# A change to a kernel

A Trainium2 kernel in Tile. Each change is traced through the code before it is run; then its result is given, and at the end why.

## The inputs

From the reference program:

~~~python
D_MODEL = 1024
BATCH = 1
SEQ = 1024
DEPTH = 2
GRID_W = 64
CTX_LEN = 256
N_MIXERS = 4
EPS = 1e-6
ROPE_THETA = 10000.0
Q_BLOCK = 128
FNET_GROUPS = 8
FNET_GROUP_DIM = D_MODEL // FNET_GROUPS
DIFF_HEAD_DIM = 64
DIFF_HEADS = D_MODEL // (2 * DIFF_HEAD_DIM)
HGRN_EXPAND = 128
HGRN_HEADS = D_MODEL // HGRN_EXPAND
HGRN_HEAD_V = D_MODEL // HGRN_HEADS
HGRN_FORGET_DIM = HGRN_HEADS * HGRN_EXPAND
HGRN_CHUNK = 64
GQA_HEAD_DIM = 128
GQA_Q_HEADS = D_MODEL // GQA_HEAD_DIM
GQA_KV_HEADS = 2
GQA_GROUP = GQA_Q_HEADS // GQA_KV_HEADS
D_FF = -(-8 * D_MODEL // (3 * 256)) * 256
N_FNET_LAYERS = len(range(0, DEPTH, N_MIXERS))
N_DIFF_LAYERS = len(range(1, DEPTH, N_MIXERS))
N_HGRN_LAYERS = len(range(2, DEPTH, N_MIXERS))
N_GQA_LAYERS = len(range(3, DEPTH, N_MIXERS))
kernel_name = 'hybrid_interleaved_dit_trunk'
_drawn_inputs = setup_inputs
def setup_inputs(seed: int = 0) -> dict:
    key = jax.random.key(seed)
    ks = iter(jax.random.split(key, 32))
    D = D_MODEL
    def nrm(shape, scale):
        return jax.random.normal(next(ks), shape, jnp.float32) * scale
    def gain(shape):
        return 1.0 + nrm(shape, 0.05)
    return {
        'x': nrm((BATCH, SEQ, D), 1.0),
        'c': nrm((BATCH, D), 1.0),
        'ctx': nrm((BATCH, CTX_LEN, D), 1.0),
        'c_ctx': nrm((D,), 1.0),
        'w_ada': nrm((DEPTH, D, 6 * D), 0.5 * D ** -0.5),
        'b_ada': nrm((DEPTH, 6 * D), 0.02),
        'norm_gain': gain((DEPTH, 2, D)),
        'ffn_w_in': nrm((DEPTH, D, 2 * D_FF), D ** -0.5),
        'ffn_w_out': nrm((DEPTH, D_FF, D), D_FF ** -0.5),
        'fnet_w_out': nrm((N_FNET_LAYERS, D, D), D ** -0.5),
        'fnet_b_out': nrm((N_FNET_LAYERS, D), 0.02),
        'diff_w_in': nrm((N_DIFF_LAYERS, D, 3 * D), D ** -0.5),
        'diff_q_gain': gain((N_DIFF_LAYERS, 2, DIFF_HEAD_DIM)),
        'diff_k_gain': gain((N_DIFF_LAYERS, 2, DIFF_HEAD_DIM)),
        'diff_lambda': nrm((N_DIFF_LAYERS, 4, DIFF_HEAD_DIM), 0.1),
        'diff_subln_gain': gain((N_DIFF_LAYERS, 2 * DIFF_HEAD_DIM)),
        'diff_w_out': nrm((N_DIFF_LAYERS, D, D), D ** -0.5),
        'hgrn_w_in': nrm((N_HGRN_LAYERS, D, 5 * D), D ** -0.5),
        'hgrn_lower_bound': nrm((2, DEPTH, HGRN_FORGET_DIM), 1.0),
        'hgrn_norm_gain': gain((N_HGRN_LAYERS, HGRN_HEAD_V)),
        'hgrn_w_out': nrm((N_HGRN_LAYERS, D, D), D ** -0.5),
        'gqa_w_in': nrm((N_GQA_LAYERS, D, (GQA_Q_HEADS + 2 * GQA_KV_HEADS) * GQA_HEAD_DIM), D ** -0.5),
        'gqa_q_gain': gain((N_GQA_LAYERS, GQA_HEAD_DIM)),
        'gqa_k_gain': gain((N_GQA_LAYERS, GQA_HEAD_DIM)),
        'gqa_w_out': nrm((N_GQA_LAYERS, D, D), D ** -0.5),
    }
def setup_inputs(seed=0):
    import zlib
    import numpy as np
    out = dict(_drawn_inputs(seed))
    spreads = {}
    factors = {'fnet_b_out': 8.0,
     'diff_q_gain': 8.0,
     'diff_k_gain': 8.0,
     'diff_lambda': 4.231,
     'diff_subln_gain': 5.649}
    for name, (base, spread) in spreads.items():
        noise = np.random.default_rng([zlib.crc32(name.encode()), seed]).standard_normal(out[name].shape)
        drawn = base * np.exp(spread * noise) if base else spread * noise
        out[name] = __import__('jax').numpy.asarray(drawn.astype(out[name].dtype))
    for name, factor in factors.items():
        out[name] = (out[name] * factor).astype(out[name].dtype)
    return out
~~~

## The kernel

This version passes the check below. Parts that the changes do not touch are left out, as marked.

~~~python
import math
from contextlib import ExitStack
import numpy as np
import concourse.bass as bass
import concourse.tile as tile
from concourse import mybir
from concourse.masks import make_identity
F32 = mybir.dt.float32
F32R = mybir.dt.float32r
BF16 = mybir.dt.bfloat16
I32 = mybir.dt.int32
AF = mybir.ActivationFunctionType
ALU = mybir.AluOpType
AX = mybir.AxisListType
PSUM = bass.MemoryType.PSUM
DRAM = bass.MemoryType.DRAM
P = 128
D = 1024
NC = D // P
L = 1024
LC = 256
T = L + LC
DFF = 2816
NF = DFF // P
H = 8
HD = 64
EPS = 1e-6
LAM_INIT = 0.8 - 0.6 * math.exp(-0.3)
TGS = [(0, 512, 0), (512, 512, 0), (1024, 256, 1)]
def trunk(tc, a, dbg=None, stop=99):
    nc = tc.nc
    V, S, G, PE = nc.vector, nc.scalar, nc.gpsimd, nc.tensor
    es = ExitStack()
    cst = es.enter_context(tc.tile_pool(name="cst", bufs=1))
    dram = es.enter_context(tc.tile_pool(name="scratch", bufs=1, space=DRAM))
    def r32(ap):
        return ap.bitcast(F32)
    def mm3(out, wh, wl, mh, ml, start, stop):
        PE.matmul(out, wh, mh, start=start, stop=False)
        PE.matmul(out, wh, ml, start=False, stop=False)
        PE.matmul(out, wl, mh, start=False, stop=stop)
    def split(hl, src, lo_eng=None):
        S.activation(out=hl[:, 0], in_=src, func=AF.Copy)
        (lo_eng or V).tensor_tensor(out=hl[:, 1], in0=src, in1=r32(hl[:, 0]), op=ALU.subtract)
    def rsqrt_ops(y, v, t, steps=3):
        yi = y.bitcast(I32)
        V.tensor_scalar(yi, v.bitcast(I32), 1, None, op0=ALU.logical_shift_right)
# ... lines 48 to 50 left out
        for _ in range(steps):
# ... lines 52 to 68 left out
    def later(n, fn):
        pend.append([n, fn])
    def tick(n=1):
        for _ in range(n):
# ... lines 73 to 80 left out
    def flush():
        while pend:
# ... lines 83 to 90 stand in the diff
    ps = main.enter_context(tc.tile_pool(name="ps", bufs=8, space=PSUM, reuse_waits="tile"))
    wp = main.enter_context(tc.tile_pool(name="wp", bufs=8))
    sp = main.enter_context(tc.tile_pool(name="sp", bufs=4))
    up = main.enter_context(tc.tile_pool(name="up", bufs=1))
    turn = [0]
    def unit(k, dtype=F32R):
        return up.tile([P, 2, 512], dtype, name=f"un{k}", bufs=1)
    def bank():
        return ps.tile([P, 512], F32, name="ps")
    def u4():
        turn[0] += 1
        return unit((2, 3, 4, 16, 17)[turn[0] % 5])
    def u4a():
        return u4() if up5 is None else up5.tile([P, 2, 512], F32R, name="u4a", bufs=8)
    up5 = None
    def u2():
# ... lines 107 to 118 stand in the diff
            nc.sync.dma_start(raw, src)
# ... lines 120 to 125 stand in the diff
    fm = ph1.enter_context(tc.tile_pool(name="fm", bufs=1, side="right"))
    mo = fm.tile([P, 2, 4, 512], F32R, name="mo")
    me = fm.tile([P, 2, 2, 512], F32R, name="me")
    mc = fm.tile([P, 2, 2, 256], F32R, name="mc")
    cs = cst.tile([P, 2, P], F32, name="cs")
    PAIRS = (0, 2, 1, 3)
    xs_ = {}
    for n, i in enumerate(PAIRS):
        for h in range(2):
            xs_[i, h] = wbig("x0")
            nc.sync.dma_start(xs_[i, h], xl[(i + 4 * h) * P:(i + 4 * h + 1) * P, :])
        G.dma_start(mo[:, :, i], a["dfto"][:, i * P:(i + 1) * P, :].rearrange("s p k -> p s k"))
# ... lines 138 to 143 stand in the diff
    nc.sync.dma_start(rows1[8:16, :], a["c_ctx"].rearrange("(k p) -> k p", p=P))
    nc.sync.dma_start(rows1[16:112, :], a["b_ada"].rearrange("l (k p) -> (l k) p", p=P))
    nc.sync.dma_start(rows2[0:32, :], a["norm_gain"].rearrange("l m (k p) -> (l m k) p", p=P))
# ... lines 147 to 153 stand in the diff
    subln = vec[:, 152:153]
    mods = [cst.tile([P, 2, 48], F32, name=f"mods{l}") for l in range(2)]
    def vectors():
        pv = bank()
        PE.transpose(out=pv[:, 0:112], in_=rows1, identity=ident[:112, :112])
        PE.transpose(out=pv[:, 112:153], in_=rows2, identity=ident[:41, :41])
# ... lines 160 to 183 stand in the diff
        accs = {c: abuf(c) if abuf else wp.tile([P, 512], F32, name=f"acc{c}", bufs=1) for c in conds}
        ws = {}
        def araw(name):
            return wp.tile([P, 512], F32, name=name, tag="araw", bufs=2)
# ... lines 188 to 191 left out
        def fin():
            for c in conds:
                pt = bank()
                for j in range(4):
                    PE.transpose(out=pt[:, j * P:(j + 1) * P], in_=accs[c][:, j * P:(j + 1) * P], identity=ident)
                dst = mods[l][:, c, blk * 4:blk * 4 + 4]
                V.tensor_reduce(out=dst, in_=pt.rearrange("p (j d) -> p j d", j=4), axis=AX.X, op=ALU.add)
                V.tensor_tensor(out=dst, in0=dst, in1=bada[l][:, blk * 4:blk * 4 + 4], op=ALU.add)
        for ch in range(ahead):
            load(ch)
        for ch in range(NC):
# ... lines 203 to 221 left out
    def ada_chain(l, blks, dve=(), done=None):
        late = []
        def finish():
            blk, fin = late.pop()
            fin()
            if done:
                done(blk)
        for blk, conds, *kw in blks:
            n = 0
            for fin in ada_steps(l, blk, conds, dve, **(kw[0] if kw else {})):
                if fin:
                    late.append((blk, fin))
                    break
                n += 1
                if late and n == 5:
                    finish()
                yield True
            else:
                if done:
                    done(blk)
        while late:
            for _ in range(3):
                yield True
            finish()
    def pump(g, n):
        for _ in range(n):
            if next(g, "end") == "end":
                return
    def mod(l, c, kind):
        return mods[l][:, c, kind * 8:kind * 8 + 8]
    def amul(l, c, which):
        t = cst.tile([P, NC], F32, name=f"amul{l}{c}{which}")
        V.scalar_tensor_tensor(out=t, in0=mod(l, c, 1 + 3 * which), scalar=1.0, in1=gain[l][which],
                               op0=ALU.add, op1=ALU.mult)
        return t
    fds = {dh: [unit(8 * dh + k) for k in range(8)] for dh in range(2)}
    xcs = []
    for i in range(2):
        x = unit(16 + i, F32).rearrange("p s d -> p (s d)")
        nc.sync.dma_start(x, xc[i * P:(i + 1) * P, :])
# ... lines 262 to 274 stand in the diff
        ss = rs[nm]
        V.tensor_scalar(ss[:, 0], ss[:, 0], 1.0 / D, EPS, op0=ALU.mult, op1=ALU.add)
        yield
        yield from rsqrt_ops(ss[:, 1], ss[:, 0], ss[:, 2])
# ... lines 279 to 282 left out
        S.activation(out=xb, in_=xb, func=AF.Copy, scale=r[:, 1:2])
# ... lines 284 to 286 left out
        V.tensor_tensor(out=f, in0=xa, in1=xb, op=ALU.subtract)
        yield
        fo[i, dh] = fds[dh][i]
        S.activation(out=fo[i, dh][:, 0], in_=f, func=AF.Copy)
        G.tensor_tensor(out=xa, in0=xa, in1=xb, op=ALU.add)
        yield
        V.tensor_tensor(out=fo[i, dh][:, 1], in0=f, in1=r32(fo[i, dh][:, 0]), op=ALU.subtract)
# ... lines 294 to 308 left out
    def odd_mm(pt, i, dc):
        u = fo[i, dc // 4]
        dsl = slice((dc % 4) * P, (dc % 4 + 1) * P)
        mm3(pt, u[:, 0, dsl], u[:, 1, dsl], mo[:, 0, i], mo[:, 1, i], i == PAIRS[0], i == PAIRS[-1])
    def even_mm(dc):
        pt = bank()
# ... lines 315 to 323 left out
    def even_evac(dc, pt):
        u = ue[dc] = uslot(dc, 1)
        p3 = pt.rearrange("p (m k) -> p m k", m=2)
        hl = [u[:, s].rearrange("p (k m) -> p m k", m=2) for s in range(2)]
        S.activation(out=hl[0], in_=p3, func=AF.Copy)
        V.tensor_tensor(out=hl[1], in0=p3, in1=r32(hl[0]), op=ALU.subtract)
    def odd_evac(dc, pt):
        uo[dc] = uslot(dc, 0)
        split(uo[dc], pt)
    ada_sc = ada_pe(0, 1)
    half = []
    def own_buf(k):
        if not half:
            for u in (2, 3, 4, 16, 17):
# ... lines 338 to 347 stand in the diff
        run(fold(i, 0))
        if n == 0:
# ... lines 350 to 356 stand in the diff
            nx = PAIRS[n + 1]
            squares([xs_[nx, h] for h in range(2)], f"x{nx}")
# ... lines 359 to 381 stand in the diff
        for i in range(2):
            dsl = slice(dq * 256, (dq + 1) * 256)
            hl = fc[i, dq] = u2()
# ... lines 385 to 388 left out
    yts = {}
# ... lines 390 to 393 left out
        pt = bank()
# ... lines 395 to 400 left out
        S.activation(out=uc[:, 0], in_=pt[:, 0:256], func=AF.Copy, scale=sc)
        V.scalar_tensor_tensor(out=uc[:, 1], in0=pt[:, 0:256], scalar=sc, in1=r32(uc[:, 0]), op0=ALU.mult, op1=ALU.subtract)
        return uc
    def group_mats(dc):
        m = fm.tile([P, 2, 2, P], F32R, name="csa", bufs=2)
        sc = A1[0][:, dc:dc + 1]
        S.activation(out=m[:, 0], in_=cs, func=AF.Copy, scale=sc)
        V.scalar_tensor_tensor(out=m[:, 1], in0=cs, scalar=sc, in1=r32(m[:, 0]), op0=ALU.mult, op1=ALU.subtract)
        return m
# ... lines 410 to 416 stand in the diff
        pr = fm.tile([P, 512], F32, name="gp", bufs=2)
        p, q = pr[:, 0:257], pr[:, 257:512]
        S.activation(out=q, in_=pq[:, 1:256], func=AF.Copy)
        S.activation(out=p, in_=pp[:, 0:257], func=AF.Copy)
        pp = bank()
# ... lines 422 to 432 stand in the diff
        group(pp[:, 0:256], csu, 0, uc, slice(0, 256))
        group(pp[:, 256:512], csu, 1, uc, slice(0, 256))
        q = s2()
        S.activation(out=q[:, 1:128], in_=pp[:, 385:512], func=AF.Copy)
        yc = ycs[:, dc % 2]
        V.tensor_copy(yc[:, 0:129:128], pp[:, 0:129:128])
        V.tensor_tensor(out=yc[:, 1:128], in0=pp[:, 1:128], in1=q[:, 1:128], op=ALU.subtract)
        V.tensor_tensor(out=yc[:, 255:128:-1], in0=pp[:, 1:128], in1=q[:, 1:128], op=ALU.add)
        G.tensor_copy(y0[:, 1, dc:dc + 1], yc[:, 0:1])
        def rest():
# ... lines 443 to 452 stand in the diff
        for j in range(n // P):
            x = wbig("xr")
            nc.sync.dma_start(x, (xc if c else xl)[(0 if c else t0) + j * P:(0 if c else t0) + (j + 1) * P, :])
            xs.append(x)
# ... lines 457 to 475 stand in the diff
            V.tensor_scalar(sh[:, :, c], mod(0, c, 0), 16.0 if c else 32.0, None, op0=ALU.mult)
        pz = bank()
        for k in range(NC):
            PE.matmul(pz[:, 2 * k:2 * k + 2], cs[:, 0], sh[:, k], start=True, stop=True)
        V.tensor_tensor(out=y0, in0=y0, in1=pz[:, 0:16].rearrange("p (k c) -> p c k", c=2), op=ALU.add)
        hl = sp.tile([P, 2, 2, NC], F32R, name="y0hl", bufs=1)
        V.tensor_copy(hl[:, 0], y0)
        V.tensor_tensor(out=hl[:, 1], in0=y0, in1=r32(hl[:, 0]), op=ALU.subtract)
        for c in range(2):
# ... lines 485 to 506 stand in the diff
    XT = xp.tile([P, NC, T], F32, name="XT")
    xt = [XT[:, :, t0:t0 + n] for t0, n, _ in TGS]
    def xturn(g, xs):
        t0, n, c = TGS[g]
        for k in range(NC):
# ... lines 512 to 518 stand in the diff
        nt = n // P
        acc = sp.tile([P, 512], F32, name="nacc", bufs=1)[:, 0:n]
        for k in range(NC):
            xk = xt[g][:, k]
# ... lines 523 to 540 left out
        def apply(dg):
            rb = bank()[:, 0:n]
            PE.matmul(rb, ones, dg.rearrange("p j q -> p (j q)"), start=True, stop=True)
            for k in range(NC):
                tt = s2()[:, 0:n]
                V.scalar_tensor_tensor(out=tt, in0=xt[g][:, k], scalar=Am[:, k:k + 1], in1=rb,
                                       op0=ALU.mult, op1=ALU.mult)
                S.activation(out=hs[k][:, 0], in_=tt, func=AF.Identity, bias=sh[:, k:k + 1])
                V.scalar_tensor_tensor(out=hs[k][:, 1], in0=tt, scalar=sh[:, k:k + 1], in1=r32(hs[k][:, 0]),
# ... lines 550 to 559 stand in the diff
                t0, n, c = TGS[g]
                pt = bank()[:, 0:n]
                for k in range(NC):
                    ksl = slice((k % 4) * P, (k % 4 + 1) * P)
                    mm3(pt, wu[k // 4][:, 0, ksl], wu[k // 4][:, 1, ksl], ins(g, k)[:, 0], ins(g, k)[:, 1], k == 0, k == NC - 1)
                xs = xt[g][:, nn]
                V.scalar_tensor_tensor(out=xs, in0=pt, scalar=gmod[c][:, nn:nn + 1], in1=xs, op0=ALU.mult, op1=ALU.add)
                if g != gs[-1]:
                    tick()
            if each:
                each(nn)
            tick()
    def hunits(g):
        return [u2() if g == 2 else unit(8 + k if g else (5, 6, 7, 18, 19, 20, 0, 1)[k]) for k in range(NC)]
    g1 = [mod(0, c, 2) for c in range(2)]
    hs = {}
    ORD = (1, 0, 2)
# ... lines 577 to 584 stand in the diff
            xturn(0, xr[0])
            xr[2] = xload(2)
# ... lines 587 to 597 stand in the diff
        blocks = [tuple(range(2 * b, 2 * b + 2)) for b in range(NF // 2 - 1)] + [(NF - 2,), (NF - 1,)]
        acts = {}
        def win(f):
            return [[wload(a["ffn_w_in"][l, h * 512:(h + 1) * 512, c0:c0 + P].rearrange("(k p) n -> p k n", p=P))
# ... lines 602 to 622 left out
        def down(fs, wo, g):
            t0, n, c = TGS[g]
            for nn in range(NC):
# ... lines 626 to 630 left out
                xs = xt[g][:, nn]
# ... lines 632 to 634 left out
        for b, fs in enumerate(blocks[:-2]):
# ... lines 636 to 646 left out
            wo = wout(fs)
# ... lines 648 to 653 left out
        wo = None
        for g in last:
            gate_up(fb, wb, (g,))
            if wo is None:
                wo = wout((fa, fb))
            down((fa, fb), wo, g)
            after(g)
    xres = dram.tile([P, NC, L], F32, name="xres")
    h1 = {}
    A3 = {}
    def mods1(blk):
        if blk == 3:
            for c in range(2):
                A3[c] = amul(1, c, 0)
    ada1_ = ada_chain(1, [(blk, (0, 1) if blk < 4 else (0,)) for blk in range(12)], done=mods1)
    def pace(g):
        def step():
# ... lines 671 to 676 stand in the diff
            for _ in ada0:
                pass
            pace(ada1_)
    def after0(g):
        t0, n, c = TGS[g]
        if c == 0:
            nc.sync.dma_start(xres[:, :, t0:t0 + n], xt[g])
        h1[g] = hunits(g)
        norm_mod(g, A3[c], mod(1, c, 0), h1[g], d1={1: 4, 2: 4, 0: 3}[g], d2=1, pool=g != 1)
    ffn(0, ORD, hs, [mod(0, c, 5) for c in range(2)], ada1, after0, (1, 2, 0))
    if dbg and "XT0b" in dbg:
        nc.sync.dma_start(dbg["XT0b"], XT)
    kD = dram.tile([2 * H, P, T], F32, name="kD")
# ... lines 690 to 696 stand in the diff
        pt = bank()
        for k in range(NC):
            hk = h1[g][k]
            PE.matmul(pt, hk[:, 0, tsl], ws[k][:, 0], start=k == 0, stop=False)
            PE.matmul(pt, hk[:, 0, tsl], ws[k][:, 1], start=False, stop=False)
            PE.matmul(pt, hk[:, 1, tsl], ws[k][:, 0], start=False, stop=k == NC - 1)
# ... lines 703 to 709 stand in the diff
    ws = qkv_w(4)
    for t in (4, 5, 6, 7, 8, 9, 0, 1, 2, 3):
        while id(h1[2 if t > 7 else t // 4]) not in ready:
            tick()
        v_tile(t, 4, ws)
    flush()
    ph2.close()
    ph3 = ExitStack()
# ... lines 718 to 746 stand in the diff
        for i, t in enumerate(ts):
            xn, t1 = q2("xn"), q2("t1")
            V.tensor_tensor(out=xn.rearrange("p (b d) -> p b d", b=8), in0=pts[i].rearrange("p (b d) -> p b d", b=8),
                            in1=y[:, 8 * i:8 * i + 8].unsqueeze(2).broadcast_to([P, 8, HD]), op=ALU.mult)
            x4, t4 = (z.rearrange("p (b d) -> p b d", b=4) for z in (xn, t1))
            if t < 8:
                V.tensor_tensor(out=t4, in0=x4, in1=tabs[:, typ, 0, t].unsqueeze(1).broadcast_to([P, 4, P]), op=ALU.mult)
                G.tensor_tensor(out=x4, in0=x4, in1=tabs[:, typ, 1, t].unsqueeze(1).broadcast_to([P, 4, P]), op=ALU.mult)
                G.tensor_tensor(out=t1.rearrange("p (b s d) -> p b s d", b=8, s=2), in0=t1.rearrange("p (b s d) -> p b s d", b=8, s=2),
                                in1=xn.rearrange("p (b s d) -> p b s d", b=8, s=2)[:, :, ::-1, :], op=ALU.add)
# ... lines 757 to 783 stand in the diff
        for c in range(2):
            nc.sync.dma_start(r32(heads[h][0][c]), kD[2 * h + c])
    def load_q(h, qg):
        qsl = slice(qg * 512, (qg + 1) * 512)
        qs = kq.tile([P, 2, 2, 512], F32R, name="q")
        for c in range(2):
            src = qD[2 * h + c, :, qsl]
            nc.sync.dma_start(r32(qs[:, c, 0]), src)
# ... lines 792 to 798 stand in the diff
            flush()
            ph3.close()
            phq = ExitStack()
            kq = phq.enter_context(tc.tile_pool(name="kq", bufs=2, side="right", reuse_waits="tile"))
            load_k(0)
            load_q(0, 0)
# ... lines 805 to 811 stand in the diff
    pss = ph4.enter_context(tc.tile_pool(name="pss", bufs=2, space=PSUM, reuse_waits="tile"))
    pst = ph4.enter_context(tc.tile_pool(name="pst", bufs=2, space=PSUM, reuse_waits="tile"))
    lp = ap.tile([P, 4, HD], F32, name="lp", bufs=1)
    nc.sync.dma_start(lp.rearrange("p a b -> p (a b)"), a["diff_lambda"].rearrange("o a b -> o (a b)").broadcast_to([P, 4 * HD]))
    lpp = ap.tile([P, 2, HD], F32, name="lpp", bufs=1)
    V.tensor_tensor(out=lpp, in0=lp[:, 0:4:2], in1=lp[:, 1:4:2], op=ALU.mult)
    ls = cst.tile([P, 4], F32, name="ls")
    V.tensor_reduce(out=ls[:, 0:2], in_=lpp, axis=AX.X, op=ALU.add)
    S.activation(out=ls[:, 2:4], in_=ls[:, 0:2], func=AF.Exp)
    nlam = cst.tile([P, 1], F32, name="nlam")
    V.tensor_tensor(out=nlam, in0=ls[:, 3:4], in1=ls[:, 2:3], op=ALU.subtract)
    V.tensor_scalar(nlam, nlam, -LAM_INIT, None, op0=ALU.add)
    sg = cst.tile([P, 1], F32, name="sg")
# ... lines 825 to 831 stand in the diff
            nc.sync.dma_start(r32(vs[:, s]), vD[s, :, h * P:(h + 1) * P].rearrange("(t p) e -> p t e", p=P))
        heads[h].append(vs)
    def qk_units(h, qg):
        if (h, qg) not in queries:
# ... lines 836 to 842 left out
        wts = [None] * 4
        es_ = {}
# ... lines 845 to 848 left out
        def unit(j, c):
            jsl = slice(j * P, (j + 1) * P)
            col = lambda i: st[:, i, j:j + 1]
            sc = pss.tile([P, 2, 512], F32, name="sc")
            for bk in range(2):
                scores(sc[:, bk], c, jsl, slice(bk * 512, (bk + 1) * 512))
            if c == 0:
                ct[j] = pst.tile([P, 2, LC], F32, name="ct", bufs=1)
                for cc in range(2):
                    scores(ct[j][:, cc], cc, jsl, slice(L, T))
            e = ap.tile([P, T], F32, name=f"e{c}", bufs=NE[c])
            V.tensor_scalar(e[:, 0:L], sc.rearrange("p a b -> p (a b)"), -1.0, 3.0e38, op0=ALU.mult, op1=ALU.min, accum_out=col(c))
            V.tensor_scalar(e[:, L:T], ct[j][:, c], -1.0, col(c), op0=ALU.mult, op1=ALU.min, accum_out=col(4 + c))
            S.activation(out=e, in_=e, func=AF.Exp, scale=-1.0, bias=col(4 + c), accum_out=col(10 + c))
            es_[c] = e
# ... lines 864 to 869 stand in the diff
                    S.activation(out=es_[1], in_=es_[1], func=AF.Copy, scale=col(12))
                G.tensor_tensor(out=es_[0], in0=es_[0], in1=es_[1], op=ALU.add)
                wts[j] = es_[0]
        return [lambda j=j, c=c: unit(j, c) for j in range(4) for c in range(2)], st, wts
    posts = {}
    def post(h, qg, po, st):
# ... lines 876 to 880 left out
        S.activation(out=of, in_=po, func=AF.Copy)
        def p1():
            pt = pst.tile([P, 512], F32, name="pt")
# ... lines 884 to 897 left out
        def norm(qs):
# ... lines 899 to 901 left out
            for q in qs:
# ... lines 903 to 905 left out
                later(5 + q if both else 2, lambda q=q, on=on: p2(q, on))
        def p2(q, on):
            pt = pst.tile([P, 512], F32, name="pt")
# ... lines 909 to 915 stand in the diff
    groups = [(h, qg) for h in range(H) for qg in range(2)]
    stream = []
    info = {}
    def need(gi):
        if gi < len(groups) and gi not in info:
            units, st, wts = qk_units(*groups[gi])
            info[gi] = (st, wts)
            stream.extend(units)
    done = 0
# ... lines 925 to 934 left out
    def oproj0():
        w = a["diff_w_out"][0]
        os_ = []
        def osp(k):
            o = ap.tile([P, 2, 512], F32R, name="os", tag="e0" if k < 7 else "e1", bufs=NE[0] if k < 7 else NE[1])
            split(o, oT[0, k])
            os_.append(o)
        for k in range(7):
# ... lines 943 to 959 stand in the diff
            for k in range(NC):
                if k == 7 and nn == 0:
                    while (0, 7) not in oT:
# ... lines 963 to 965 left out
                mm3(pt, wu[k // 4][:, 0, ksl], wu[k // 4][:, 1, ksl], os_[k][:, 0], os_[k][:, 1], k == 0, k == NC - 1)
                if k == 3:
                    yield
# ... lines 969 to 975 stand in the diff
        st, wts = info[gi]
        vs = heads[h][1]
        po = pst.tile([P, 512], F32, name="po", bufs=1)
        for kt in range(10):
            pt = pst.tile([P, 512], F32, name="pt")
# ... lines 981 to 983 left out
            split(wt, pt)
            advance(8 * (gi + 1) + LEAD + (8 * (kt + 1) + 9) // 10)
            PE.matmul(po, vs[:, 0, kt], wt[:, 0], start=kt == 0, stop=False)
# ... lines 987 to 992 stand in the diff
    while next(op0, "end") != "end":
        tick()
    flush()
    if dbg and "oT" in dbg:
        for h in range(H):
# ... lines 998 to 1027 stand in the diff
        for j in range(n // P):
            tsl = slice(j * P, (j + 1) * P)
            o = wp.tile([P, 2, 512], F32, name="o", tag="raw2", bufs=2)
            for q in range(2):
                pt = bank()
                for k in range(4):
                    PE.transpose(out=pt[:, k * P:(k + 1) * P], in_=xt[g][:, q * 4 + k, tsl], identity=ident)
                (S.copy if q else V.tensor_copy)(out=o[:, q], in_=pt)
            nc.sync.dma_start(out[t0 + j * P:t0 + (j + 1) * P, :], o.rearrange("p a b -> p (a b)"))
# ... lines 1037 to 1042 stand in the diff
    def rnd(x):
        b = np.ascontiguousarray(x, dtype=np.float32).view(np.uint32).astype(np.uint64)
# ... lines 1045 to 1048 left out
def consts():
# ... lines 1050 to 1065 left out
    rope = np.stack([np.concatenate([co, co], 1), np.concatenate([si, -si], 1)]).astype(f32)
# ... lines 1067 to 1082 left out
~~~

## The check

Each version is built for the chip and then run in the instruction-level simulator with its race detector on. The run must end, and the outputs must be finite and agree with the reference within bounds. A version can fail by a data race, a semaphore race, a deadlock, NaN or inf, wrong values, a read of memory that it has not written, or a refusal by the build. The simulator fills memory that was never written with NaN and refuses most reads of bytes that still belong to an earlier tile. Tile gives a tile its slot at its first write; tiles of one tag take their slots in the order in which the code first writes them, while other ready work may be reordered; a deadlock over slots is found when the kernel is built.

## Change 1, to the kernel above

~~~diff
--- before.py
+++ after.py
@@ -83,8 +83,6 @@
             tick()
     ident = cst.tile([P, P], F32, name="ident")
     make_identity(nc, ident)
-    identr = cst.tile([P, P], F32R, name="identr")
-    V.tensor_copy(identr, ident)
     ones = cst.tile([P, P], F32, name="ones")
     V.memset(ones, 1.0)
     main = ExitStack()
@@ -107,12 +105,17 @@
         return up.tile([P, 2, 256], F32R, name="u2", bufs=10)
     def s2():
         return sp.tile([P, 512], F32, name="s2", bufs=4)
+    late = False
     def whl():
+        if late:
+            turn[0] += 1
+            return kq.tile([P, 2, 512], F32R, name="wo", tag=f"k{turn[0] % 2}") if turn[0] % 8 < 4 else \
+                wp.tile([P, 2, 512], F32R, name="whl", bufs=4)
         return wp.tile([P, 2, 512], F32R, name="whl", bufs=8)
     def wbig(name):
         return wp.tile([P, 1024], F32, name=name, tag="whl", bufs=8)
-    def wload(src, lo_eng=None):
-        raw = wp.tile([P, 512], F32, name="raw", bufs=3)
+    def wload(src, lo_eng=None, extra=False):
+        raw = wp.tile([P, 512], F32, name="raw", tag="araw" if extra else "raw", bufs=2 if extra else 3)
         if len(src.shape) == 3:
             nc.sync.dma_start(raw.rearrange("p (a b) -> p a b", a=src.shape[1]), src)
         else:
@@ -120,6 +123,8 @@
         w = whl()
         split(w, raw, lo_eng)
         return w
+    def out_units(w, n):
+        return [wload(w[h * 512:(h + 1) * 512, n * P:(n + 1) * P].rearrange("(k p) n -> p k n", p=P)) for h in range(2)]
     xl = a["x"].rearrange("o t d -> (o t) d")
     xc = a["ctx"].rearrange("o t d -> (o t) d")
     ph1 = ExitStack()
@@ -138,6 +143,7 @@
         if n % 2:
             j = n // 2
             G.dma_start(me[:, :, j], a["dfte"][:, j * P:(j + 1) * P, :].rearrange("s p k -> p s k"))
+    nc.sync.dma_start(cs, a["dftg"].rearrange("m p k -> p m k"))
     rows1 = fm.tile([112, P], F32, name="rows1")
     rows2 = fm.tile([41, P], F32, name="rows2")
     nc.sync.dma_start(rows1[0:8, :], a["c"].rearrange("o (k p) -> (o k) p", p=P))
@@ -147,7 +153,10 @@
     nc.sync.dma_start(rows2[32:40, :], a["fnet_b_out"].rearrange("o (k p) -> (o k) p", p=P))
     nc.sync.dma_start(rows2[40:41, :], a["diff_subln_gain"])
     vec = cst.tile([P, 153], F32, name="vec")
-    cond = cst.tile([P, NC, 2], F32, name="cond")
+    cond = cst.tile([P, NC, 32], F32, name="cond")
+    V.memset(cond, 0.0)
+    quarters = cst.tile([P, 2], F32, name="quarters")
+    V.tensor_reduce(out=quarters, in_=ident.rearrange("p (j c) -> p c j", j=4)[:, 0:2], axis=AX.X, op=ALU.add)
     bada = [vec[:, 16:64], vec[:, 64:112]]
     gain = [[vec[:, 112 + 16 * l + 8 * m:120 + 16 * l + 8 * m] for m in range(2)] for l in range(2)]
     fnet_b = vec[:, 144:152]
@@ -160,24 +169,29 @@
         V.tensor_copy(vec, pv[:, 0:153])
         S.activation(out=cond[:, :, 0], in_=vec[:, 0:8], func=AF.Silu)
         S.activation(out=cond[:, :, 1], in_=vec[:, 8:16], func=AF.Silu)
-    def ada_pe(l, half):
-        pp = bank(), bank()
+    def ada_pe(l, half, buf=None):
+        ms = []
         n = 0
-        for ch in range(NC):
-            for q in range(2):
-                w = wp.tile([P, 512], F32, name="wada", tag="raw" if n % 5 < 3 else "araw", bufs=3 if n % 5 < 3 else 2)
-                n += 1
-                c0 = half * 1024 + q * 512
-                nc.sync.dma_start(w, a["w_ada"][l, ch * P:(ch + 1) * P, c0:c0 + 512])
-                PE.matmul(pp[q][0:2, :], cond[:, ch, :], w, start=ch == 0, stop=ch == NC - 1)
+        for q in range(2):
+            pp = bank()
+            c0 = half * 1024 + q * 512
+            for c4 in range(0, NC, 4):
+                ws = []
+                for ch in range(c4, c4 + 4):
+                    w = buf(n % 8) if buf else \
+                        wp.tile([P, 512], F32, name="wada", tag="raw" if n % 5 < 3 else "araw", bufs=3 if n % 5 < 3 else 2)
+                    n += 1
+                    nc.sync.dma_start(w, a["w_ada"][l, ch * P:(ch + 1) * P, c0:c0 + 512])
+                    ws.append(w)
+                for j, w in enumerate(ws):
+                    PE.matmul(pp[32 * j:32 * j + 32, :], cond[:, c4 + j, :], w, start=c4 == 0, stop=c4 == 4)
                 yield
-        ms = [s2() for _ in range(2)]
-        for q in range(2):
-            V.tensor_copy(ms[q][0:2, :], pp[q][0:2, :])
+            ms.append(s2())
+            V.tensor_copy(ms[q], pp)
         yield
         pt = bank()
         for k in range(8):
-            PE.transpose(out=pt[:, 2 * k:2 * k + 2], in_=ms[k // 4][0:2, (k % 4) * P:(k % 4 + 1) * P], identity=ident[0:2, 0:2])
+            PE.matmul(pt[:, 2 * k:2 * k + 2], ms[k // 4][:, (k % 4) * P:(k % 4 + 1) * P], quarters, start=True, stop=True)
         V.tensor_tensor(out=mods[l][:, :, half * 8:half * 8 + 8], in0=pt[:, 0:16].rearrange("p (k c) -> p c k", c=2),
                         in1=bada[l][:, half * 8:half * 8 + 8].unsqueeze(1).broadcast_to([P, 2, 8]), op=ALU.add)
     def ada_steps(l, blk, conds, dve, wbuf=None, abuf=None, ahead=1, lag=2):
@@ -262,13 +276,12 @@
         xcs.append(x)
         if i == 0:
             G.dma_start(mc, a["dftc"].rearrange("s (i p) k -> p s i k", p=P))
-            nc.sync.dma_start(cs, a["dftg"].rearrange("m p k -> p m k"))
     rs = {}
-    def squares(xs, nm):
+    def squares(xs, nm, tag="nacc"):
         n = len(xs)
         ss = cst.tile([P, 3, n], F32, name=f"ss{nm}")
         for j, x in enumerate(xs):
-            junk = sp.tile([P, 1024], BF16, name="junk", tag="nacc", bufs=1)
+            junk = sp.tile([P, 1024], BF16, name="junk", tag=tag, bufs=1 if tag == "nacc" else 4)
             S.activation(out=junk, in_=x, func=AF.Square, accum_out=ss[:, 0, j:j + 1])
         rs[nm] = ss
     def rstd_ops(nm):
@@ -338,10 +351,9 @@
                 t = unit(u, F32)
                 half.extend(t[:, s] for s in range(2))
         return half[k]
-    own = [{"wbuf": lambda ch: own_buf(4 + ch % 6), "abuf": lambda c, n=n: own_buf(2 * n + c), "ahead": 3} for n in range(2)]
-    ada0 = ada_chain(0, [(blk, (0, 1), own[n % 2]) for n, blk in enumerate((0, 1, 6, 7, 8, 9))]
-                     + [(10, (0, 1)), (11, (0, 1))], dve=(0,), done=lambda blk: ada_done(blk))
+    ada_sh = ada_pe(0, 0)
     pts = {}
+    EARLY = 6
     squares([xs_[PAIRS[0], h] for h in range(2)], f"x{PAIRS[0]}")
     run(rstd_ops(f"x{PAIRS[0]}"))
     for n, i in enumerate(PAIRS):
@@ -350,7 +362,7 @@
             pts = {dc: bank() for dc in range(4)}
         if n == 3:
             vectors()
-            pump(ada_sc, 16)
+            pump(ada_sc, 4)
         for dc in range(4):
             odd_mm(pts[dc], i, dc)
         if n < 3:
@@ -359,23 +371,30 @@
             run(rstd_ops(f"x{nx}"), fold(i, 1))
         else:
             run(fold(i, 1))
+        if n == 0:
+            pts.update({dc: bank() for dc in range(4, EARLY)})
+        for dc in range(4, EARLY):
+            odd_mm(pts[dc], i, dc)
     for dc in range(4):
         odd_evac(dc, pts[dc])
         even_evac(dc, even_mm(dc))
     A1 = []
     for dc in range(4, 8):
-        pt = bank()
-        for i in PAIRS:
-            odd_mm(pt, i, dc)
-        odd_evac(dc, pt)
+        if dc >= EARLY:
+            pts[dc] = bank()
+            for i in PAIRS:
+                odd_mm(pts[dc], i, dc)
+        odd_evac(dc, pts[dc])
         even_evac(dc, even_mm(dc))
         if dc == 4:
             pump(ada_sc, 1)
         if dc == 5:
             pump(ada_sc, 1)
             A1.extend(amul(0, c, 0) for c in range(2))
+        if dc > 5:
+            pump(ada_sh, 1)
         if dc == 6:
-            squares(xcs, "c")
+            squares(xcs, "c", "s2")
             run(rstd_ops("c"))
     fc = {}
     for dq in range(4):
@@ -410,7 +429,7 @@
     def group_dft(dc, uc, ms):
         def group(out, mat, m, u, sl):
             mm3(out, mat[:, 0, m], mat[:, 1, m], u[:, 0, sl], u[:, 1, sl], True, True)
-        y2 = unit(16 + dc % 2, F32)
+        y2 = unit((16, 17, 15)[dc % 3], F32)
         pp, pq = bank(), bank()
         group(pp[:, 0:258], ms, 0, ue[dc], slice(0, 258))
         group(pq[:, 0:256], ms, 1, ue[dc], slice(256, 512))
@@ -422,11 +441,11 @@
         group(pp[:, 0:256], ms, 0, uo[dc], slice(0, 256))
         group(pp[:, 256:512], ms, 1, uo[dc], slice(256, 512))
         o = s2()
-        V.tensor_copy(o, pp)
+        S.activation(out=o, in_=pp, func=AF.Copy)
         G.tensor_copy(y2[:, :, 0:1].rearrange("p a b -> p (a b)"), p[:, 0:257:256])
         G.tensor_tensor(out=y2[:, 1, 510:0:-2], in0=p[:, 1:256], in1=q[:, 0:255], op=ALU.add)
         G.tensor_tensor(out=y2[:, 1, 511:0:-2], in0=o[:, 0:256], in1=o[:, 256:512], op=ALU.add)
-        G.tensor_tensor(out=y2[:, 0, 2:512:2], in0=p[:, 1:256], in1=q[:, 0:255], op=ALU.subtract)
+        V.tensor_tensor(out=y2[:, 0, 2:512:2], in0=p[:, 1:256], in1=q[:, 0:255], op=ALU.subtract)
         G.tensor_tensor(out=y2[:, 0, 1:512:2], in0=o[:, 0:256], in1=o[:, 256:512], op=ALU.subtract)
         G.tensor_copy(y0[:, 0, dc:dc + 1], y2[:, 0, 0:1])
         pp = bank()
@@ -443,10 +462,11 @@
             for g in (1, 0):
                 yts[g, dc] = unit(8 + dc if g else (5, 6, 7, 18, 19, 20, 0, 1)[dc])
                 split(yts[g, dc], y2[:, g])
+        def rest_ctx():
             y = u2()
             split(y, yc)
             yts[2, dc] = y
-        return rest
+        return rest_ctx, rest
     def xload(g):
         t0, n, c = TGS[g]
         xs = []
@@ -457,19 +477,11 @@
         return xs
     gb = cst.tile([P, 2, NC], F32, name="gb")
     A2 = {}
-    waiting = []
     ada_g = ada_pe(0, 2)
+    W0 = 8
     def g1_done():
         for c in range(2):
             V.tensor_tensor(out=gb[:, c], in0=mod(0, c, 2), in1=fnet_b, op=ALU.mult)
-    def ada_done(blk):
-        if blk == 1:
-            later(2, shift)
-        if blk == 9:
-            for c in range(2):
-                A2[c] = amul(0, c, 1)
-            while waiting:
-                waiting.pop(0)()
     def shift():
         sh = sp.tile([P, NC, 2], F32, name="sh", bufs=1)
         for c in range(2):
@@ -485,22 +497,30 @@
             for k in range(NC):
                 G.tensor_copy(yts[2 * c, k][:, :, 0:1], hl[:, :, c, k:k + 1])
     ycs = sp.tile([P, 2, 256], F32, name="ycs", tag="nacc", bufs=1)
-    prev = rest = None
+    prev = None
+    rests = []
     xr = {}
     for dc in range(NC + 1):
         cur = (ctx_dft(dc), group_mats(dc)) if dc < NC else None
         if dc:
-            nxt = group_dft(dc - 1, *prev)
-            if rest:
-                rest()
-            rest = nxt
-            pump(ada_g, 3 if dc < 7 else 1)
+            rests.append(group_dft(dc - 1, *prev))
+            for n, r in ((2, 0), (3, 1)):
+                if dc >= n:
+                    rests[dc - n][r]()
+            if dc < 4:
+                pump(ada_sh, 1)
+            if 1 < dc < 7 or dc == 8:
+                pump(ada_g, 1)
             if dc == 8:
                 g1_done()
         if dc == 6:
             xr[1] = xload(1)
+        if dc == W0:
+            first = out_units(a["fnet_w_out"][0], 0)
         prev = cur
-    rest()
+    rests[7][0]()
+    rests[6][1]()
+    rests[7][1]()
     ph1.close()
     ph2 = ExitStack()
     xp = ph2.enter_context(tc.tile_pool(name="xp", bufs=1, side="right", reuse_waits="tile"))
@@ -512,7 +532,10 @@
             pt = bank()
             for j, x in enumerate(xs):
                 PE.transpose(out=pt[:, j * P:(j + 1) * P], in_=x[:, k * P:(k + 1) * P], identity=ident)
-            S.activation(out=xt[g][:, k], in_=pt[:, 0:n], func=AF.Identity, bias=gb[:, c, k:k + 1])
+            if k % 2:
+                V.tensor_scalar(xt[g][:, k], pt[:, 0:n], gb[:, c, k:k + 1], None, op0=ALU.add)
+            else:
+                S.activation(out=xt[g][:, k], in_=pt[:, 0:n], func=AF.Identity, bias=gb[:, c, k:k + 1])
     ready = set()
     def norm_mod(g, Am, sh, hs, d1=3, d2=1, pool=False):
         t0, n, c = TGS[g]
@@ -550,10 +573,8 @@
                                        op0=ALU.add, op1=ALU.subtract)
             ready.add(id(hs))
         later(d1, rstd)
-    def out_units(w, n):
-        return [wload(w[h * 512:(h + 1) * 512, n * P:(n + 1) * P].rearrange("(k p) n -> p k n", p=P)) for h in range(2)]
-    def proj_resid(gs, w, ins, gmod, each=None):
-        nxt = out_units(w, 0)
+    def proj_resid(gs, w, ins, gmod, each=None, first=None):
+        nxt = first or out_units(w, 0)
         for nn in range(NC):
             wu, nxt = nxt, out_units(w, nn + 1) if nn + 1 < NC else None
             for g in gs:
@@ -577,8 +598,20 @@
     def fnet_norm(g):
         hs[g] = hunits(g)
         norm_mod(g, A2[TGS[g][2]], mod(0, TGS[g][2], 3), hs[g], d1=2, pool=True)
+    def ada2_():
+        yield from ada_pe(0, 3, own_buf)
+        yield from ada_pe(0, 4, own_buf)
+        for c in range(2):
+            A2[c] = amul(0, c, 1)
+        fnet_norm(1)
+    AP = 1
+    ada2 = ada2_()
+    def each2(nn):
+        pump(ada2, 1)
     def each1(nn):
-        pump(ada0, 4)
+        if nn == 0:
+            shift()
+        pump(ada2, AP)
         if nn == 1:
             xr[0] = xload(0)
         if nn == 5:
@@ -587,11 +620,8 @@
         if nn == 7:
             xturn(2, xr[2])
     xturn(1, xr[1])
-    proj_resid((1,), a["fnet_w_out"][0], lambda g, k: yts[g, k], g1, each1)
-    waiting.append(lambda: fnet_norm(1))
-    proj_resid((0, 2), a["fnet_w_out"][0], lambda g, k: yts[g, k], g1, lambda nn: pump(ada0, 4 if nn < 6 else 1))
-    while not A2:
-        next(ada0)
+    proj_resid((1,), a["fnet_w_out"][0], lambda g, k: yts[g, k], g1, each1, first)
+    proj_resid((0, 2), a["fnet_w_out"][0], lambda g, k: yts[g, k], g1, each2)
     fnet_norm(0)
     later(4, lambda: fnet_norm(2))
     def ffn(l, tgs, hs, gmod, per_block, after, last):
@@ -671,6 +701,7 @@
             if next(g, "end") != "end":
                 later(1, step)
         step()
+    ada0 = ada_chain(0, [(10, (0, 1)), (11, (0, 1))], dve=(0,))
     pace(ada0)
     def ada1(b):
         if b == 0:
@@ -690,7 +721,7 @@
     qD = dram.tile([2 * H, P, L], F32, name="qD")
     vD = dram.tile([2, T, D], F32, name="vD")
     def qkv_w(cb):
-        return [wload(a["diff_w_in"][0, k * P:(k + 1) * P, cb * 512:(cb + 1) * 512]) for k in range(NC)]
+        return [wload(a["diff_w_in"][0, k * P:(k + 1) * P, cb * 512:(cb + 1) * 512], extra=k in (3, 4)) for k in range(NC)]
     def qkv_mm(t, ws):
         g, tl = (t // 4, t % 4)
         tsl = slice(tl * P, (tl + 1) * P)
@@ -703,7 +734,7 @@
         return pt
     def v_tile(t, cb, ws):
         pt = qkv_mm(t, ws)
-        vv = u4()
+        vv = unit((18, 19, 18)[t - 7]) if cb == 5 and t > 6 else u4()
         split(vv, pt)
         nc.sync.dma_start(vD[:, t * P:(t + 1) * P, (cb - 4) * 512:(cb - 3) * 512].rearrange("s p e -> p s e"), r32(vv))
         tick()
@@ -718,29 +749,44 @@
     qp = ph3.enter_context(tc.tile_pool(name="qp", bufs=1, side="right", reuse_waits="tile"))
     tabs = qp.tile([P, 2, 2, 8, P], F32, name="tabs")
     gns = qp.tile([P, 2, P], F32, name="gns")
-    rope = qp.tile([P, 2, 8, HD], F32, name="rope")
-    nc.sync.dma_start(rope, a["rope"].rearrange("s (t p) d -> p s t d", p=P))
+    identr = qp.tile([P, P], F32R, name="identr")
+    V.tensor_copy(identr, ident)
+    rope = [s2().rearrange("p (t d) -> p t d", t=8) for _ in range(2)]
+    for i in range(2):
+        nc.sync.dma_start(rope[i], a["rope"][i].rearrange("(t p) d -> p t d", p=P))
     for j, nm in enumerate(("diff_q_gain", "diff_k_gain")):
         nc.sync.dma_start(gns[:, j, :], a[nm].rearrange("o c d -> o (c d)").broadcast_to([P, P]))
     V.tensor_scalar(gns[:, 0, :], gns[:, 0, :], HD ** -0.5, None, op0=ALU.mult)
     for j in range(2):
         for s in range(2):
             for cc in range(2):
-                V.tensor_tensor(out=tabs[:, j, s, :, cc * HD:(cc + 1) * HD], in0=rope[:, s],
+                V.tensor_tensor(out=tabs[:, j, s, :, cc * HD:(cc + 1) * HD], in0=rope[s],
                                 in1=gns[:, j, cc * HD:(cc + 1) * HD].unsqueeze(1).broadcast_to([P, 8, HD]), op=ALU.mult)
     def q2(nm, bufs=2):
         return qp.tile([P, 512], F32, name=nm, bufs=bufs)
-    def qk_tiles(ts, cb, typ, ws):
+    def qk_tiles(ts, cb, typ, ws, ahead=None):
         n = len(ts)
         sm = sp.tile([P, 3, 16], F32, name="smq", bufs=2)
         pts = []
         for i, t in enumerate(ts):
             pt = qkv_mm(t, ws)
+            nxt = qkv_w(ahead) if ahead is not None and t == ts[-1] else None
             sq = q2("sq")
             S.activation(out=sq, in_=pt, func=AF.Square)
             V.tensor_reduce(out=sm[:, 0, 8 * i:8 * i + 8], in_=sq.rearrange("p (b d) -> p b d", b=8), axis=AX.X, op=ALU.add)
             pts.append(pt)
             tick()
+        def fin(t, hl):
+            tr = u4()
+            for q in range(2):
+                pb = bank().bitcast(F32R)
+                for j in range(4):
+                    PE.transpose(out=pb[:, j * P:(j + 1) * P], in_=hl[:, q * 4 + j].rearrange("p s d -> p (s d)"), identity=identr)
+                S.activation(out=tr[:, q], in_=r32(pb), func=AF.Copy)
+            dst = (qD if typ == 0 else kD)
+            c8 = (cb % 2) * 8
+            nc.sync.dma_start(dst[c8:c8 + 8, :, t * P:(t + 1) * P].rearrange("b p t -> p b t"),
+                              r32(tr).rearrange("p s (b t) -> p (s b) t", b=4))
         v, y, tm = (sm[:, q, 0:8 * n] for q in range(3))
         V.tensor_scalar(v, v, 1.0 / HD, EPS, op0=ALU.mult, op1=ALU.add)
         rsqrt(y, v, tm)
@@ -757,27 +803,19 @@
             else:
                 V.tensor_tensor(out=t4, in0=x4, in1=gns[:, 1].unsqueeze(1).broadcast_to([P, 4, P]), op=ALU.mult)
             def halves(t=t, t1=t1):
-                hl = u4().rearrange("p s d -> p (s d)").rearrange("p (b s d) -> p b s d", b=8, s=2)
+                hl = qp.tile([P, 8, 2, HD], F32R, name="hl", bufs=2)
                 xb = t1.rearrange("p (b d) -> p b d", b=8)
                 S.activation(out=hl[:, :, 0], in_=xb, func=AF.Copy)
                 V.tensor_tensor(out=hl[:, :, 1], in0=xb, in1=r32(hl[:, :, 0]), op=ALU.subtract)
                 later(1, lambda: fin(t, hl))
-            later(1 + i, halves)
-        def fin(t, hl):
-            tr = u4()
-            for q in range(2):
-                pb = bank().bitcast(F32R)
-                for j in range(4):
-                    PE.transpose(out=pb[:, j * P:(j + 1) * P], in_=hl[:, q * 4 + j].rearrange("p s d -> p (s d)"), identity=identr)
-                S.activation(out=tr[:, q], in_=r32(pb), func=AF.Copy)
-            dst = (qD if typ == 0 else kD)
-            c8 = (cb % 2) * 8
-            nc.sync.dma_start(dst[c8:c8 + 8, :, t * P:(t + 1) * P].rearrange("b p t -> p b t"),
-                              r32(tr).rearrange("p s (b t) -> p (s b) t", b=4))
-    for cb in (2, 3, 0, 1):
-        ws = qkv_w(cb)
-        for t in range(0, 8 if cb < 2 else 10, 2):
-            qk_tiles((t, t + 1), cb, cb // 2, ws)
+            later(2 + i, halves)
+        return nxt
+    ws = qkv_w(2)
+    for cb, nx in ((2, 3), (3, 0), (0, 1), (1, 5)):
+        tiles = range(0, 8 if cb < 2 else 10, 2)
+        for t in tiles:
+            nxt = qk_tiles((t, t + 1), cb, cb // 2, ws, nx if t == tiles[-1] else None)
+        ws = nxt
     heads, queries = {}, {}
     def load_k(h):
         heads[h] = [[kq.tile([P, T], F32R, name=f"k{c}") for c in range(2)]]
@@ -792,7 +830,6 @@
             nc.sync.dma_start(r32(qs[0:HD, c, 1]), src[HD:P])
             nc.sync.dma_start(r32(qs[HD:P, c, 1]), src[0:HD])
         queries[h, qg] = qs
-    ws = qkv_w(5)
     for t in range(10):
         v_tile(t, 5, ws)
         if t == 2:
@@ -805,7 +842,9 @@
     flush()
     main.close()
     up3 = ExitStack()
-    op = up3.enter_context(tc.tile_pool(name="op", bufs=8, reuse_waits="tile"))
+    op = up3.enter_context(tc.tile_pool(name="op", bufs=1, reuse_waits="tile"))
+    def ot(k, dtype):
+        return op.tile([P, 2, 512], dtype, name=f"ot{k}")
     xt0 = up3.enter_context(tc.tile_pool(name="xt0", bufs=1, reuse_waits="tile")).tile([P, NC, 512], F32, name="xt0")
     ph4 = ExitStack()
     ap = ph4.enter_context(tc.tile_pool(name="ap", bufs=2, reuse_waits="tile"))
@@ -825,7 +864,7 @@
     V.tensor_scalar(sg, subln, 1.0 - LAM_INIT, None, op0=ALU.mult)
     oT = {}
     pairs = {}
-    NE, LEAD, POOLM = (11, 3), 5, (1, 3)
+    NE, LEAD, POOLM, RAMP = (11, 3), 5, (1, 2, 3), (1, 3)
     def load_v(h):
         vs = ap.tile([P, 2, 10, P], F32R, name="v")
         for s in range(2):
@@ -864,6 +903,10 @@
             if c == 1:
                 V.reciprocal(col(12), col(11))
                 V.scalar_tensor_tensor(out=col(12), in0=col(12), scalar=nlam, in1=col(10), op0=ALU.mult, op1=ALU.mult)
+                if (h, qg) == (0, 0) and j in RAMP:
+                    V.scalar_tensor_tensor(out=es_[0], in0=es_[1], scalar=col(12), in1=es_[0], op0=ALU.mult, op1=ALU.add)
+                    wts[j] = es_[0]
+                    return
                 if j in POOLM:
                     G.tensor_tensor(out=es_[1], in0=es_[1], in1=col(12).broadcast_to([P, T]), op=ALU.mult)
                 else:
@@ -909,7 +952,7 @@
             for j in range(4):
                 PE.transpose(out=pt[:, j * P:(j + 1) * P], in_=on[:, j * P:(j + 1) * P], identity=ident)
             if h % 2 == 0:
-                pairs[q] = op.tile([P, 2, 512], F32, name="oT")
+                pairs[q] = ot(h + q, F32)
             oT[q, h] = pairs[q][:, h % 2]
             S.activation(out=oT[q, h], in_=pt, func=AF.Copy, scale=sg)
         later(2 if both else 1, p1)
@@ -943,17 +986,28 @@
             osp(k)
             if k % 2:
                 yield
-        raws = [kq.tile([P, 4, 512], F32, name="raws", tag="q") for _ in range(2)]
-        for nn in range(NC):
+        raws = ap.tile([P, 5, 512], F32, name="raws", tag="v")
+        def weights(nn):
             wu = []
-            for h in range(2):
-                i = (2 * nn + h) % 8
-                raw = raws[i // 4][:, i % 4]
+            ring = [raws[:, (2 * nn + h) % 5] for h in range(2)]
+            nn %= NC
+            for h, raw in enumerate(ring):
                 nc.sync.dma_start(raw.rearrange("p (a b) -> p a b", a=4),
                                   w[h * 512:(h + 1) * 512, nn * P:(nn + 1) * P].rearrange("(k p) n -> p k n", p=P))
-                u = kq.tile([P, 2, 512], F32R, name="wo", tag=f"k{nn % 2}")
+                u = kq.tile([P, 2, 512], F32R, name="wo", tag=f"k{h}")
                 split(u, raw)
                 wu.append(u)
+            return wu
+        for nn in range(NC):
+            wu = weights(nn)
+            if nn == 3:
+                for k in range(5):
+                    os1(k)
+            if nn == 5:
+                for k in (5, 6):
+                    os1(k)
+                for i in range(2):
+                    nc.sync.dma_start(xt1[i], xres[:, 4 * i:4 * i + 4, 512:1024])
             if nn % 2 == 0:
                 acc = pss.tile([P, 2, 512], F32, name="acc", tag="sc")
             pt = acc[:, nn % 2]
@@ -969,7 +1023,16 @@
             xs = xt0[:, nn]
             V.scalar_tensor_tensor(out=xs, in0=pt, scalar=mod(1, 0, 2)[:, nn:nn + 1], in1=xs, op0=ALU.mult, op1=ALU.add)
             yield
-    nc.sync.dma_start(xt0, xres[:, :, 0:512])
+        first.append(weights(NC))
+    first = []
+    xt1 = []
+    osb = []
+    def os1(k):
+        if not k:
+            xt1.extend(kq.tile([P, 4, 512], F32, name="xt1", tag="q") for _ in range(2))
+        o = ot((0, 2, 4, 1, 3, 6, 5)[k], F32R)
+        split(o, oT[1, k])
+        osb.append(o)
     op0 = oproj0()
     advance(8 + LEAD)
     for gi, (h, qg) in enumerate(groups):
@@ -987,6 +1050,8 @@
             PE.matmul(po, vs[:, 1, kt], wt[:, 0], start=False, stop=False)
             PE.matmul(po, vs[:, 0, kt], wt[:, 1], start=False, stop=kt == 9)
             tick()
+            if gi == 2 and kt < NC:
+                nc.sync.dma_start(xt0[:, kt], xres[:, kt, 0:512])
             if gi == len(groups) - 1:
                 pump(op0, 1)
         post(h, qg, po, st)
@@ -998,30 +1063,28 @@
             for qg in range(2):
                 nc.sync.dma_start(dbg["oT"][h, qg], oT[qg, h])
     ph4.close()
-    phq.close()
     ph5 = ExitStack()
     ps = ph5.enter_context(tc.tile_pool(name="ps5", bufs=8, space=PSUM, reuse_waits="tile"))
     wp = ph5.enter_context(tc.tile_pool(name="wp5", bufs=8, reuse_waits="tile"))
     sp = ph5.enter_context(tc.tile_pool(name="sp5", bufs=6, reuse_waits="tile"))
     up5 = ph5.enter_context(tc.tile_pool(name="up5", bufs=8, reuse_waits="tile"))
-    def osplit(g):
-        os_ = []
-        for k in range(NC):
-            o = up5.tile([P, 2, 512], F32R, name="u4a", bufs=8)
-            split(o, oT[g, k])
-            os_.append(o)
-        return os_
-    xp = ph5.enter_context(tc.tile_pool(name="xp5", bufs=1, side="right", reuse_waits="tile"))
-    xt = [xt0, xp.tile([P, NC, 512], F32, name="xt1")]
+    class Halves:
+        def __init__(self, tiles):
+            self.tiles = tiles
+        def __getitem__(self, i):
+            return self.tiles[i[1] // 4][(i[0], i[1] % 4) + i[2:]]
+    late = True
+    turn[0] = 0
+    xt = [xt0, Halves(xt1)]
     A4 = amul(1, 0, 1)
-    nc.sync.dma_start(xt[1], xres[:, :, 512:1024])
     hs = {g: [] for g in range(2)}
     hs[0] = [up5.tile([P, 2, 512], F32R, name="h5") for _ in range(NC)]
-    os_ = osplit(1)
+    os_ = osb + [u4a()]
+    split(os_[7], oT[1, 7])
     proj_resid((1,), a["diff_w_out"][0], lambda g, k: os_[k], [mod(1, 0, 2)],
-               lambda nn: nn == 0 and norm_mod(0, A4, mod(1, 0, 3), hs[0]))
-    hs[1] = [op.tile([P, 2, 512], F32R, name="h5", tag="oT") for _ in range(NC)]
-    norm_mod(1, A4, mod(1, 0, 3), hs[1])
+               lambda nn: nn == 0 and norm_mod(0, A4, mod(1, 0, 3), hs[0], d2=2), first[0])
+    hs[1] = [ot(k, F32R) for k in range(NC)]
+    norm_mod(1, A4, mod(1, 0, 3), hs[1], d1=2)
     out = a["out"].rearrange("o t d -> (o t) d")
     def store(g):
         t0, n, c = TGS[g]
@@ -1037,6 +1100,7 @@
     ffn(1, (0, 1), hs, [mod(1, 0, 5)], lambda b: None, store, (0, 1))
     flush()
     ph5.close()
+    phq.close()
     up3.close()
     es.close()
 def _split(m):
~~~

### Trace

1. Diff, hunk by hunk.
 - `identr` leaves `cst` and returns later in `qp`.
 - `whl` gains a `late` branch on `kq` tags k0/k1 plus four `wp` slots. `wload` gains `extra`. `out_units` moves up.
 - The `cs` load moves earlier.
 - `cond` becomes [P,8,32] with a memset, and `quarters` [P,2] is new.
 - `ada_pe` is rewritten: four 32-row column tiles in one bank, a `quarters` matmul, and an optional `buf`.
 - `squares` takes a tag.
 - `ada0` is cut to blocks 10 and 11, and `ada_sh = ada_pe(0, 0)` is new.
 - `EARLY = 6` adds two banks, and the pump counts change.
 - `group_dft` uses units 16, 17 and 15, with some ops moved between engines. `rest` is split in two.
 - `ada_done` is removed, `shift()` moves to `each1`, and `ada2_` computes kinds 3 and 4.
 - `xturn` alternates engines, and `proj_resid` takes `first`.
 - In the QKV phase, weights are prefetched, `hl` has its own tag and `rope` sits in s2.
 - In attention, `op` becomes named `ot{k}`, and `RAMP`, `weights`, `os1` and `xt1` in `kq` appear. `phq` closes last.

2. Are the quadrant writes of the new `ada_pe` legal? `PE.matmul(pp[32 * j:32 * j + 32, :], cond[:, c4 + j, :], w, start=c4 == 0, stop=c4 == 4)`: the stationary operand is [128,32], the moving operand [128,512], and the output is 32 partitions of one bank. For j=0..3 the outputs start at 0, 32, 64 and 96. The Trainium skill's page on PSUM says that groups in different quadrants of one bank are independent, so four open groups with their own `start` do not clear one another. Each quadrant sums two chunks: j and 4+j. All 128 rows of `pp` are written before `V.tensor_copy(ms[q], pp)`, because 32 columns of `cond` are fed and columns 2..31 come from `V.memset(cond, 0.0)`.

3. Does `quarters` sum correctly? `ident.rearrange("p (j c) -> p c j", j=4)[:, 0:2]` is [P,2,4]. Reduced over j it gives 1 where p mod 32 equals c. The matmul with lhsT `ms[k // 4][:, 128 columns]` gives out[m,c] = sum over j of ms[32j+c, m], which is the whole contraction. Each `start=True` clears bits only, and nothing accumulates afterwards, so earlier columns stay intact.

4. How many resumptions does one `ada_pe` need? q=0: c4=0 ends in yield 1, c4=4 in yield 2. q=1: after the copy of ms[0], yields 3 and 4. Then comes the copy of ms[1] and the outer `yield`, number 5. The sixth resumption runs the `quarters` matmuls and the write `V.tensor_tensor(out=mods[l][:, :, half * 8:half * 8 + 8], ...)`. Six pumps are therefore needed; with five, the mods write is never issued.

5. `ada_sc`: `pump(ada_sc, 4)` at n=3 after `vectors()`, one at dc=4, one at dc=5. That is 4+1+1 = 6. The write to columns 8..15 is issued before `A1.extend(amul(0, c, 0) ...)`, which reads kind 1, so this one is complete.

6. `ada_g`: `if 1 < dc < 7 or dc == 8: pump(ada_g, 1)` fires at dc=2,3,4,5,6 and 8, six times. The sixth is at dc=8, just before `g1_done()` reads kind 2. Complete.

7. `ada_sh`: in `for dc in range(4, 8)`, `if dc > 5: pump(ada_sh, 1)` fires at dc=6 and 7, reaching yields 1 and 2. In the later loop, `if dc < 4: pump(ada_sh, 1)` sits under `if dc:`, so dc=0 is skipped.
 - dc=1: copy of ms[0], then q1 c4=0, yield 3.
 - dc=2: yield 4.
 - dc=3: copy of ms[1], yield 5.
 
 The total is five. Does another line resume it? The name is introduced by this diff, so untouched left-out lines cannot hold it, and the diff has only these two pumps. The generator stays suspended before its last section.

8. Could something else write `mods[0][:, :, 0:8]`? `ada_pe(0,1)` writes 8..15, `(0,2)` 16..23, `(0,3)` 24..31, `(0,4)` 32..39. `ada0` now lists only blocks 10 and 11, whose `fin` writes columns 40..47. The old chain had blocks 0 and 1, which wrote 0..7; they are gone. `mods` comes from `cst.tile([P, 2, 48], ...)` with no memset, and `vectors` writes only `vec` and `cond`. No writer is left.

9. Who reads those columns? `each1` at nn=0 calls `shift()`, which does `V.tensor_scalar(sh[:, :, c], mod(0, c, 0), 16.0 if c else 32.0, ...)`; `mod(0, c, 0)` is `mods[0][:, c, 0:8]`. `each` runs in the first `proj_resid` unconditionally. Those SBUF bytes lie in a bufs=1 tile of the constants pool, which was opened first and stays open, so they hold the simulator's NaN fill and not an earlier tile's data. From there the value enters `pz`, then `y0`, then column 0 of every `yts`, and from there the residual. This is a read of bytes that were never written, on every schedule.

10. Remaining places: banks. At n=3, six `pts` plus `pv` make seven. After `pv` is released, `pp` of q=0 and then q=1 raise the peak to eight, and neither the odd matmuls nor `odd_evac`, which then frees `pts`, needs a new bank. No shortage shows.

11. Unit 15 for y2 at dc=2 and 5, against `yts[1,7]` = unit 15: `rests[5][1]` runs at dc=8 and `rests[7][1]` after the loop, so the order holds. Whether `uslot` keeps `ue` or `uo` of a late dc in unit 15 is in left-out lines, so this stays open.

12. `ot` reuse: `os1` takes slots 0,2,4,1,3,6,5. Slot 1 holds oT[1,0] and oT[1,1], read by k=0 and 1 before k=3 writes. Slot 3 holds oT[1,2] and oT[1,3], read by k=2 and 3 before k=4. Slot 5 holds oT[1,4] and oT[1,5], read by k=4 and 5 before k=6. Slot 6 needs oT[0,7], which nn=0 already waits for. Consistent.

13. `raws` in tag `v`: 5·512·4 = 10240 bytes, and `v` is 2·10·128·4 = 10240, the same. `wo` at 4096 bytes fits in the k tags of 5120. In `junk`, 1024 BF16 is 2048 bytes, equal to s2. `identr` is written in `qp` before its only user, `fin`.

14. Weighing: the missing sixth resumption of `ada_sh` is certain. It leaves `shift()` reading the kind-0 modulation that nothing wrote. The NaN fill would carry on to the output, but the unwritten read is met first. A slot deadlock through the unseen `uslot` is merely possible. The forecast is a failure by a read of never-written memory, with NaN as its visible consequence.

Verdict before the run: it reads memory that it has not written, or goes out of bounds (chance of passing: 4 in 100).

### Result

The version read memory that it had not written, or went out of bounds.

~~~text
RuntimeError: Attempt to read data for sbuf tensor mods0_122 (id: 25) accessed memory that's uninitialized
~~~

## Trying a fix

Steps 7 to 9 found this fault: `mods0_122` in the message is the tile `mods[0]`, whose columns 0 to 7 get no write because `ada_sh` is resumed five times. The repair owes it a sixth resumption before `shift()`; dc=4 continues its pacing.

~~~diff
--- before.py
+++ after.py
@@ -508,5 +508,5 @@
                 if dc >= n:
                     rests[dc - n][r]()
-            if dc < 4:
+            if dc < 5:
                 pump(ada_sh, 1)
             if 1 < dc < 7 or dc == 8:
~~~

The pumps now number two plus four, so the write of `mods[0][:, :, 0:8]` is issued at dc=4, long before `each1` calls `shift()`. It takes one more bank and keeps two `s2` tiles until that point, beside the `o` and `q` of `group_dft`. The remaining risk is a later fault that this read hid, as in the attention or final phase. Chance of passing: 86 in 100.

The patched version passed the check.

The run confirms that the sixth resumption removes the unwritten read and that no further fault shows in the simulator; the patched version was not run on a chip. The patch cures the fault and gives up no part of the change, and only the pacing gains one trip. A last `pump(ada_sh, 1)` just before `shift()` in `each1` would issue the same write, but both `s2` tiles of `ada_sh` would then stay in use through every later `group_dft`, while `ada_g` holds two more from dc=6 to dc=8 in a tag of four; no run tested whether that builds.

## Why change 1 failed

The deciding rule is in the code: a suspended generator issues nothing past its last `yield`, so its final section exists only if one more resumption follows.

In the passing kernel, blocks 0 and 1 of `ada0` wrote these columns, and `if blk == 1: later(2, shift)` queued the reader only once they were done. A chip would be harmed too (not run): whatever bytes SBUF holds would go through `pz` into `y0` and the result.

The trace in hindsight. Steps 4, 7, 8 and 9 decided it: six resumptions needed, 2+3=5 given, no other writer, and a reader in `each1`.

Step 9 is false at "column 0 of every `yts`". The line is `G.tensor_copy(yts[2 * c, k][:, :, 0:1], ...)` with c in 0 and 1, so only `yts[0, k]` and `yts[2, k]` are written; group 1 is untouched. Step 1 is false at "`phq` closes last": `up3.close()` and `es.close()` follow `phq.close()`. The finding depends on neither.

Recounted, the six pumps of `ada_sc`, the six of `ada_g` and the byte sums of step 13 hold. Step 11 left unit 15 open because of the left-out `uslot`. The patched version leaves that line unchanged and passes, so in the simulator it raises no fault. The trace named no second fault, and the run showed none.

To carry over. When a change splits work into a generator advanced by counted pumps, count the yields, add one for the code after the last, and compare with the trips that really pump it before the first reader of its result. Where the old completion callback that queued the reader is removed, nothing enforces that count by itself: drain the generator before the reader, or issue the reader inside the generator behind the write, as `ada2_` does.
